# A change to a kernel

A Trainium2 kernel in Tile for eight cores. Each change is traced through the code before it is run; then its result is given, and at the end why.

## The inputs

From the reference program:

~~~python
D_MODEL = 1024
BATCH = 1
SEQ = 1024
DEPTH = 1
CONV_CH = D_MODEL // 2
CONV_WIDTH = 31
DA_HEADS = 4
DA_HEAD_DIM = 64
DA_V_DIM = 2 * DA_HEAD_DIM
ATTN_W = DA_HEADS * DA_V_DIM
N_BRANCH = 2
COL_CONV = 2 * CONV_CH
COL_Q = DA_HEADS * 2 * DA_HEAD_DIM
COL_K = DA_HEADS * 2 * DA_HEAD_DIM
COL_V = ATTN_W
COL_GATE = N_BRANCH * D_MODEL
IN_COLS = COL_CONV + COL_Q + COL_K + COL_V + COL_GATE
N_GROUPS = 4
EXPERTS_PER_GROUP = 8
N_EXPERTS = N_GROUPS * EXPERTS_PER_GROUP
TOP_K_IN_GROUP = 2
D_EXPERT = D_MODEL // 2
Q_BLOCK = 128
ROW_BLOCK = 128
EPS = 1e-6
kernel_name = "hybrid_conv_diffattn_hmoe_block"
_drawn_inputs = setup_float32
def setup_float32(seed: int = 0) -> dict:
    key = jax.random.key(0)
    ks = jax.random.split(key, 26)
    f32 = jnp.float32
    def nrm(k, shape, scale):
        return jax.random.normal(k, shape, f32) * scale
    L, D, C = DEPTH, D_MODEL, CONV_CH
    return {
        "x": nrm(ks[0], (BATCH, SEQ, D), 1.0),
        "attn_norm_g": 1.0 + nrm(ks[1], (L, D), 0.05),
        "w_in": nrm(ks[2], (L, D, IN_COLS), D ** -0.5),
        "conv_dw_w": nrm(ks[3], (L, CONV_WIDTH, C), CONV_WIDTH ** -0.5),
        "conv_dw_b": nrm(ks[4], (L, C), 0.02),
        "conv_ln_g": 1.0 + nrm(ks[5], (L, C), 0.05),
        "conv_ln_b": nrm(ks[6], (L, C), 0.02),
        "w_conv_out": nrm(ks[7], (L, C, D), C ** -0.5),
        "q_norm_g": 1.0 + nrm(ks[8], (L, DA_HEAD_DIM), 0.05),
        "k_norm_g": 1.0 + nrm(ks[9], (L, DA_HEAD_DIM), 0.05),
        "lambda_q1": nrm(ks[10], (L, DA_HEAD_DIM), 0.1),
        "lambda_k1": nrm(ks[11], (L, DA_HEAD_DIM), 0.1),
        "lambda_q2": nrm(ks[12], (L, DA_HEAD_DIM), 0.1),
        "lambda_k2": nrm(ks[13], (L, DA_HEAD_DIM), 0.1),
        "subln_g": 1.0 + nrm(ks[14], (L, DA_V_DIM), 0.05),
        "w_attn_out": nrm(ks[15], (L, ATTN_W, D), ATTN_W ** -0.5),
        "w_out": nrm(ks[16], (L, D, D), D ** -0.5),
        "ffn_norm_g": 1.0 + nrm(ks[17], (L, D), 0.05),
        "w_router_group": nrm(ks[18], (L, D, N_GROUPS), D ** -0.5),
        "b_router_group": nrm(ks[19], (L, N_GROUPS), 0.01),
        "w_router_expert": nrm(ks[20], (L, D, N_EXPERTS), D ** -0.5),
        "b_router_expert": nrm(ks[21], (L, N_EXPERTS), 0.01),
        "w_gate_e": nrm(ks[22], (L, N_EXPERTS, D, D_EXPERT), D ** -0.5),
        "w_up_e": nrm(ks[23], (L, N_EXPERTS, D, D_EXPERT), D ** -0.5),
        "w_down_e": nrm(ks[24], (L, N_EXPERTS, D_EXPERT, D), D_EXPERT ** -0.5),
    }
def setup_float32(seed=0):
    import zlib
    import numpy as np
    out = dict(_drawn_inputs(seed))
    spreads = {}
    factors = {'conv_ln_b': 3.378, 'lambda_q1': 4.68, 'b_router_group': 5.086, 'b_router_expert': 4.785}
    for name, (base, spread) in spreads.items():
        noise = np.random.default_rng([zlib.crc32(name.encode()), seed]).standard_normal(out[name].shape)
        drawn = base * np.exp(spread * noise) if base else spread * noise
        out[name] = __import__('jax').numpy.asarray(drawn.astype(out[name].dtype))
    for name, factor in factors.items():
        out[name] = (out[name] * factor).astype(out[name].dtype)
    return out
def setup_inputs():
    return {k: jnp.asarray(v).astype(jnp.bfloat16) for k, v in setup_float32(0).items()}
~~~

## The kernel

This version passes the check below.

~~~python
from contextlib import ExitStack
import concourse.bass as bass
from concourse import mybir
from concourse.libnrt import CoreAddress, get_dma_mask_from_physical
from concourse.masks import make_identity
from concourse.replica_groups import logical_to_physical_core_id
BF = mybir.dt.bfloat16
F32 = mybir.dt.float32
I32 = mybir.dt.int32
U32 = mybir.dt.uint32
A = mybir.ActivationFunctionType
OP = mybir.AluOpType
AX = mybir.AxisListType
ET = mybir.EngineType
G8 = [list(range(8))]
EPS = 1e-6
NB = 8
CAP = 64
LOOPS = 3
def input_shard_spec():
    e = ("core_a", "core_b", "hbm")
    return {
        "w_gate_e": (None, e, None, None),
        "w_up_e": (None, e, None, None),
        "w_down_e": (None, e, None, None),
        "conv_dw_w": (None, None, e),
        "conv_dw_b": (None, e),
    }
def kernel(tc, ins, outs):
    nc = tc.nc
    pid = nc.sync.partition_id()
    V, S, PE, PL = nc.vector, nc.scalar, nc.tensor, nc.gpsimd
    with (
        tc.sbuf_pool(name="const", bufs=1) as cp,
        tc.sbuf_pool(name="big", bufs=1) as bp,
        tc.sbuf_pool(name="wts", bufs=1) as wp,
        tc.sbuf_pool(name="work", bufs=2) as wk,
        tc.psum_pool(name="ps", bufs=1) as pp,
        tc.tile_pool(name="dram", bufs=1, space=bass.MemoryType.DRAM) as dp,
        tc.manual_schedule(engines={ET.PE, ET.Activation, ET.DVE, ET.Pool, ET.SP}),
    ):
        def bank(shape, tag, bufs, dt=F32):
            return pp.tile(shape, dt, name="ps_" + tag, tag=tag, bufs=bufs)
        ident = cp.tile([128, 128], BF, name="ident")
        make_identity(nc, ident[:])
        ones = cp.tile([128, 128], BF, name="ones")
        V.memset(ones[:], 1.0)
        tri = cp.tile([128, 128], BF, name="tri")
        PL.affine_select(out=tri[:], in_=ones[:], pattern=[[1, 128]], compare_op=OP.is_ge,
                         fill=0.0, base=0, channel_multiplier=-1)
        stri = cp.tile([128, 128], BF, name="stri")
        PL.affine_select(out=stri[:], in_=ones[:], pattern=[[1, 128]], compare_op=OP.is_ge,
                         fill=0.0, base=-1, channel_multiplier=-1)
        negh = cp.tile([128, 16], F32, name="negh")
        V.memset(negh[:], -0.5)
        iota1 = cp.tile([128, 128], F32, name="iota1")
        PL.iota(iota1[:], [[1, 128]], base=1, channel_multiplier=0, allow_small_or_imprecise_dtypes=True)
        iota1b = cp.tile([128, 128], BF, name="iota1b")
        V.tensor_copy(iota1b[:], iota1[:])
        V.memset(iota1b[:,64:128],9999.0)
        pcol = cp.tile([128, 1], F32, name="pcol")
        PL.iota(pcol[:], [[0, 1]], base=0, channel_multiplier=1, allow_small_or_imprecise_dtypes=True)
        w_in = ins["w_in"][0]
        xin = ins["x"][0]
        xs = [bp.tile([128, 1024], BF, name=f"x{b}", offset=b * 2048) for b in range(NB)]
        wall = bp.tile([128, 8, 384], BF, name="wall", offset=32768)
        wgt = bp.tile([128, 8, 256], BF, name="wgt", offset=38912)
        def wcol(off, n):
            return w_in[:, bass.ds(off, n)].rearrange("(k p) f -> p k f", p=128)
        def ldx(b):
            nc.sync.dma_start(out=xs[b][:], in_=xin[b * 128:(b + 1) * 128, :])
        rowa = cp.tile([8, 128], BF, name="rowa")
        S.dma_start(out=rowa[:], in_=ins["attn_norm_g"][0].rearrange("(k p) -> k p", p=128))
        rows = cp.tile([32, 128], BF, name="rows")
        V.memset(rows[:], 0.0)
        cw = cp.tile([32, 128], BF, name="cw")
        V.memset(cw[:], 0.0)
        ldx(0)
        ldx(1)
        nc.sync.dma_start(out=wall[:, :, 0:64], in_=wcol(1024 + pid * 64, 64))
        nc.sync.dma_start(out=wall[:, :, 64:128], in_=wcol(1536 + pid * 64, 64))
        nc.sync.dma_start(out=wall[:, :, 320:384], in_=wcol(512 + pid * 64, 64))
        nc.sync.dma_start(out=wall[:, :, 128:192], in_=wcol(pid * 64, 64))
        nc.sync.dma_start(out=wall[:, :, 192:320], in_=wcol(2048 + (pid // 2) * 128, 128))
        for b in range(2, 8):
            ldx(b)
        bc = cp.tile([128, 6, 64], BF, name="bc")
        dwb = cp.tile([128, 64], BF, name="dwb")
        br = cp.tile([128, 40], BF, name="br")
        V.memset(br[:, 4:8], -1e30)
        for i, n in enumerate(["q_norm_g", "k_norm_g"]):
            PL.dma_start(out=bc[:, i, :], in_=ins[n][0].partition_broadcast(128))
        PL.dma_start(out=cw[0:31, 0:64], in_=ins["conv_dw_w"][0])
        PL.dma_start(out=cw[1:31, 64:128], in_=ins["conv_dw_w"][0, 0:30, :])
        lng = wp.tile([128, 512], BF, name="lng")
        lnb = wp.tile([128, 512], BF, name="lnb")
        def late_loads():
            PL.dma_start(out=dwb[:], in_=ins["conv_dw_b"][0].partition_broadcast(128))
            PL.dma_start(out=rows[8:16, :], in_=ins["ffn_norm_g"][0].rearrange("(k p) -> k p", p=128))
            PL.dma_start(out=lng[:], in_=ins["conv_ln_g"][0].partition_broadcast(128))
            PL.dma_start(out=lnb[:], in_=ins["conv_ln_b"][0].partition_broadcast(128))
            PL.dma_start(out=rows[24:25, :], in_=ins["subln_g"][:, :])
            for i, n in enumerate(["lambda_q1", "lambda_k1", "lambda_q2", "lambda_k2"]):
                PL.dma_start(out=bc[:, 2 + i, :], in_=ins[n][0].partition_broadcast(128))
            PL.dma_start(out=br[:, 0:4], in_=ins["b_router_group"][0].partition_broadcast(128))
            PL.dma_start(out=br[:, 8:40], in_=ins["b_router_expert"][0].partition_broadcast(128))
        nc.sync.dma_start(out=wgt[:], in_=wcol(2560 + pid * 256, 256))
        xo = wp.tile([128, 1024], BF, name="xo")
        nc.sync.dma_start(out=xo[:], in_=xin[bass.ds(pid * 128, 128), :])
        wco = bp.tile([128, 4, 1024], BF, name="wco", offset=98304)
        nc.sync.dma_start(out=wco[:], in_=ins["w_conv_out"][0].rearrange("(k p) f -> p k f", p=128))
        wao = bp.tile([128, 4, 1024], BF, name="wao", offset=106496)
        nc.sync.dma_start(out=wao[:], in_=ins["w_attn_out"][0].rearrange("(k p) f -> p k f", p=128))
        wout = bp.tile([128, 8, 1024], BF, name="wout", offset=114688)
        nc.sync.dma_start(out=wout[:], in_=ins["w_out"][0].rearrange("(k p) f -> p k f", p=128))
        wr = wp.tile([128, 8, 40], BF, name="wr")
        PL.memset(wr[:, :, 4:8], 0.0)
        nc.sync.dma_start(out=wr[:, :, 0:4], in_=ins["w_router_group"][0].rearrange("(k p) f -> p k f", p=128))
        nc.sync.dma_start(out=wr[:, :, 8:40], in_=ins["w_router_expert"][0].rearrange("(k p) f -> p k f", p=128))
        GO = {0: (48, 56, 64), 1: (72, 80, 88), 2: (40, 32, 24), 3: (0, 8, 16)}
        weg, weu, wed = {}, {}, {}
        yd = [dp.tile([1152, 512], BF, name=f"yd{hf}") for hf in range(2)]
        def ld_e(w, e, gate=True):
            o = GO[e][w] * 1024
            if w < 2:
                t = (weg, weu)[w][e] = bp.tile([128, 8, 512], BF, name=f"w{w}e{e}", offset=o)
                src = ins[("w_gate_e", "w_up_e")[w]][0, e]
            else:
                t = wed[e] = bp.tile([128, 4, 1024], BF, name=f"w{w}e{e}", offset=o)
                src = ins["w_down_e"][0, e]
            if gate:
                V.memset(t[0:1, 0, 0:1], 0.0)
            nc.sync.dma_start(out=t[:], in_=src.rearrange("(k p) f -> p k f", p=128))
        def ld_z(hf):
            nc.sync.dma_start(out=yd[hf][0:1024, :].rearrange("(b p) f -> p b f", p=128),
                              in_=zero[:].unsqueeze(1).to_broadcast([128, 8, 512]))
        def rsq(out, ssq, n, scale):
            t = wk.tile([128, n], F32, name="rsq_t", tag=f"rsq{n}")
            PL.tensor_scalar(out=t[:], in0=ssq, scalar1=scale, scalar2=EPS, op0=OP.mult, op1=OP.add)
            PL.tensor_tensor(out=out, in0=t[:], in1=negh[:, 0:n], op=OP.pow)
        gat = cp.tile([128, 8], F32, name="gat")
        pt = bank([128, 8], "t", 2, BF)
        PE.transpose(pt[:], rowa[:], ident[0:8, 0:8])
        V.tensor_copy(gat[:], pt[:])
        def late_consts():
            pt = bank([128, 32], "t", 2, BF)
            PE.transpose(pt[:], rows[:], ident[0:32, 0:32])
            V.tensor_copy(gcol[:], pt[:])
            V.tensor_scalar_mul(subg[:], gcol[:, 24:25], 0.8)
        gcol = cp.tile([128, 32], F32, name="gcol")
        wrf = wp.tile([128, 8, 40], F32, name="wrf")
        identf = cp.tile([128, 128], F32, name="identf")
        vals = wp.tile([128, 8, 2, 4, 2], BF, name="vals")
        def wr_consts():
            late_consts()
            for k in range(8):
                V.tensor_scalar_mul(wrf[:, k, :], wr[:, k, :], gcol[:, 8 + k:9 + k])
            V.tensor_copy(identf[:], ident[:])
            V.tensor_copy(vals[:, :, 0, :, 0], pcol[:].unsqueeze(2).to_broadcast([128, 8, 4]))
            for b in range(8):
                V.memset(vals[:, b, 1, :, 0], 128.0 * (b + 1))
        def lam_consts():
            V.tensor_tensor(out=lp[:], in0=bc[:, 2:6:2, :], in1=bc[:, 3:6:2, :], op=OP.mult)
            V.tensor_reduce(out=ls[:], in_=lp[:], axis=AX.X, op=OP.add)
            S.activation(le[:], ls[:], A.Exp)
            V.tensor_tensor(out=nlam[:], in0=le[:, 1:2], in1=le[:, 0:1], op=OP.subtract)
            V.tensor_scalar_add(nlam[:], nlam[:], -0.2)
        subg = cp.tile([128, 1], F32, name="subg")
        cwt = cp.tile([128, 32], F32, name="cwt")
        wd = cp.tile([128, 16, 64], BF, name="wd")
        id2 = cp.tile([128, 64], BF, name="id2")
        def conv_consts():
            pt2 = bank([128, 32], "t", 2, BF)
            PE.transpose(pt2[:], cw[:], ident[0:32, 0:32])
            V.tensor_copy(cwt[:], pt2[:])
            V.tensor_copy(id2[0:64, :], ident[0:64, 0:64])
            V.tensor_copy(id2[64:128, :], ident[64:128, 64:128])
            for i in range(16):
                j = 30 - 2 * i
                V.tensor_scalar(out=wd[:, i, :], in0=id2[:], scalar1=cwt[:, j:j + 1], scalar2=0.5,
                                op0=OP.mult, op1=OP.mult)
        gqk = cp.tile([128, 64], F32, name="gqk")
        gqe = cp.tile([128, 64], F32, name="gqe")
        gmax = cp.tile([128, 1], F32, name="gmax")
        nbound = cp.tile([128, 1], F32, name="nbound")
        ibound = cp.tile([128, 1], I32, name="ibound")
        def qk_consts():
            V.scalar_tensor_tensor(out=gqk[:], in0=bc[:, 0, :], scalar=0.125, in1=bc[:, 1, :], op0=OP.mult, op1=OP.mult)
            V.tensor_scalar_mul(gqe[:], gqk[:], EPS ** -0.5)
            V.tensor_reduce(out=gmax[:], in_=gqk[:], axis=AX.X, op=OP.max, apply_absolute_value=True)
            V.tensor_scalar_mul(nbound[:], gmax[:], -64.0)
            V.tensor_scalar(out=ibound[:], in0=gmax[:], scalar1=64.0, scalar2=1e6, op0=OP.mult, op1=OP.min)
        lp = cp.tile([128, 2, 64], F32, name="lp")
        ls = cp.tile([128, 2], F32, name="ls")
        le = cp.tile([128, 2], F32, name="le")
        nlam = cp.tile([128, 1], F32, name="nlam")
        hT = bp.tile([128, 8, 1024], BF, name="hT", offset=16384)
        qkT = wp.tile([64, NB, 2, 128], BF, name="qkT", tag="tqk")
        va = wp.tile([128, NB, 193], BF, name="va", tag="tva")
        V.memset(va[:, :, 192:193], 1.0)
        y2 = wp.tile([128, 33 + 1024], BF, name="y2", tag="ty")
        V.memset(y2[:, 0:33], 0.0)
        osend = bp.tile([128, NB, 128], F32, name="osend", offset=0)
        csend = wp.tile([128, NB, 64], BF, name="csend")
        gsend = bp.tile([128, NB, 256], BF, name="gsend", offset=43008)
        ssx = cp.tile([128, 8], F32, name="ssx")
        msx = cp.tile([128, 8], F32, name="msx")
        rx = cp.tile([128, 8], F32, name="rx")
        ssq = cp.tile([128, 16], F32, name="ssq")
        rqk = cp.tile([128, 16], F32, name="rqk")
        cps = bank([128, NB, 64], "c", 1)
        pj = {}
        prs = {}
        ths = {}
        def st_t(b):
            p = bank([128, 8, 128], "t", 2, BF)
            for k in range(8):
                PE.transpose(p[:, k, :], xs[b][:, k * 128:(k + 1) * 128], ident[:])
            V.tensor_tensor(out=hT[:, :, b * 128:(b + 1) * 128], in0=p[:],
                            in1=gat[:].unsqueeze(2).to_broadcast([128, 8, 128]), op=OP.mult)
            junk = wk.tile([128, 1024], BF, name="junk", tag="ba")
            c = slice(b, b + 1)
            S.activation(junk[:], xs[b][:], A.Square, scale=0.03125, accum_out=ssx[:, c])
            PL.tensor_scalar(out=msx[:, c], in0=ssx[:, c], scalar1=EPS, scalar2=None, op0=OP.add)
            PL.tensor_tensor(out=rx[:, c], in0=msx[:, c], in1=negh[:, 0:1], op=OP.pow)
        def st_p(b):
            p = bank([128, 384], "m", 2)
            pj[b] = p
            for k in range(8):
                PE.matmul(p[:], hT[:, k, b * 128:(b + 1) * 128], wall[:, k, :], start=(k == 0), stop=(k == 7))
            sq = wk.tile([128, 128], BF, name="sq")
            for i in range(2):
                S.activation(sq[:, i * 64:(i + 1) * 64], p[:, i * 64:(i + 1) * 64], A.Square, scale=0.125 * EPS ** -0.5,
                             accum_out=ssq[:, 2 * b + i:2 * b + i + 1])
            c = slice(2 * b, 2 * b + 2)
            t = wk.tile([128, 2], F32, name="tqk")
            PL.tensor_scalar(out=t[:], in0=ssq[:, c], scalar1=msx[:, b:b + 1], scalar2=None, op0=OP.add)
            PL.tensor_tensor(out=rqk[:, c], in0=t[:], in1=negh[:, 0:2], op=OP.pow)
            th = wk.tile([128, 64], BF, name="th")
            S.activation(th[:], p[:, 320:384], A.Tanh, scale=rx[:, b:b + 1])
            S.mul(va[:, b, 0:192], p[:, 128:320], rx[:, b:b + 1])
            ths[b] = th
        def st_c(b):
            p = pj.pop(b)
            th = ths.pop(b)
            yy = wk.tile([128, 2, 64], BF, name="yy")
            V.scalar_tensor_tensor(out=yy[:], in0=th[:].unsqueeze(1).to_broadcast([128, 2, 64]), scalar=1.0,
                                   in1=va[:, b, 0:64].unsqueeze(1).to_broadcast([128, 2, 64]), op0=OP.add, op1=OP.mult)
            qk = wk.tile([128, 2, 64], BF, name="qk")
            V.scalar_tensor_tensor(out=qk[:, 0, :], in0=p[:, 0:64], scalar=rqk[:, 2 * b:2 * b + 1], in1=gqe[:],
                                   op0=OP.mult, op1=OP.mult)
            V.tensor_scalar(out=qk[:, 1, :], in0=p[:, 64:128], scalar1=rqk[:, 2 * b + 1:2 * b + 2],
                            scalar2=EPS ** -0.5, op0=OP.mult, op1=OP.mult)
            p2 = bank([128, 3, 128], "t", 2, BF)
            PE.transpose(p2[:, 2, :], yy[:].rearrange("p a c -> p (a c)"), ident[:])
            PE.transpose(p2[0:64, 0, :], qk[:, 0, :], ident[:])
            PE.transpose(p2[0:64, 1, :], qk[:, 1, :], ident[:])
            V.tensor_copy(qkT[:, b, :, :], p2[0:64, 0:2, :])
            V.tensor_copy(y2[0:64, 32 + b * 128:160 + b * 128], p2[0:64, 2, :])
            V.tensor_copy(y2[64:128, 33 + b * 128:161 + b * 128], p2[64:128, 2, :])
        def st_s(b):
            pr = wk.tile([128, NB, 128], BF, name="pr", tag="pr")
            prs[b] = pr
            for g in range(0, b + 1, 4):
                n = min(4, b + 1 - g)
                s = bank([128, 4, 128], "s", 2)
                for j in range(n):
                    PE.matmul(s[:, j, :], qkT[:, g + j, 1, :], qkT[:, b, 0, :], start=True, stop=True)
                S.activation(pr[:, g:g + n, :], s[:, 0:n, :], A.Exp, bias=nbound[:])
            V.tensor_tensor(out=pr[:, b, :], in0=pr[:, b, :], in1=tri[:], op=OP.mult)
        def st_o(b, osend, tag="o", bufs=1):
            pr = prs.pop(b)
            o = bank([128, 129], tag, bufs)
            for kb in range(b + 1):
                PE.matmul(o[:], pr[:, kb, :], va[:, kb, 64:193], start=(kb == 0), stop=(kb == b))
            rl = wk.tile([128, 1], F32, name="rl")
            V.reciprocal(rl[:], o[:, 128:129])
            V.tensor_scalar_mul(osend[:, b, :], o[:, 0:128], rl[:])
        def st_v(b):
            for i in range(16):
                c0 = 32 + b * 128 - 2 * i
                PE.matmul(cps[:, b, :], y2[:, c0:c0 + 128], wd[:, i, :], start=(i == 0), stop=(i == 15),
                          skip_group_check=True)
        def st_g(b):
            p = bank([128, 256], "m", 2)
            for k in range(8):
                PE.matmul(p[:], hT[:, k, b * 128:(b + 1) * 128], wgt[:, k, :], start=(k == 0), stop=(k == 7))
            S.activation(gsend[:, b, :], p[:], A.Tanh, scale=rx[:, b:b + 1])
        crecv = wp.tile([128, 8, 64], BF, name="crecv")
        orecv = wp.tile([128, 8, 128], F32, name="orecv", tag="to")
        grecv = wp.tile([128, 8, 256], BF, name="grecv")
        wl = wp.tile([128, 8, 4], F32, name="wl")
        h2d = dp.tile([1024, 1024], BF, name="h2d")
        es = ExitStack()
        cc = es.enter_context(tc.collective(replica_groups=G8, sems=7, shared_outs=[crecv[:], orecv[:], grecv[:], wl[:], h2d[:]]))
        def exchange(i, out, in_, **pattern):
            inc = cc.remote_dma_broadcast_einops(out, in_, remote_sem=cc.sems[i], **pattern)
            cc.wait_inc(cc.sems[i], inc, acquire=[out])
        st_t(0)
        st_t(1)
        conv_consts()
        V.tensor_scalar_mul(wall[:, :, 320:384], wall[:, :, 320:384], 0.5)
        qk_consts()
        late_loads()
        for i in range(9):
            if i < 8:
                st_p(i)
            if i >= 1:
                st_c(i - 1)
            if i + 2 < 8:
                st_t(i + 2)
            if i >= 2:
                st_o(i - 2, osend)
            if i >= 1:
                st_s(i - 1)
                st_v(i - 1)
            if i == 5:
                V.tensor_scalar_mul(wgt[:], wgt[:], 0.5)
                st_g(0)
            if 3 <= i <= 7:
                ld_e(*((0, 0), (1, 0), (2, 0), (0, 1), (1, 1))[i - 3])
            if i == 6:
                wr_consts()
                bound = nc.values_load(ibound[0:1, 0:1], engines=[ET.PE, ET.Activation, ET.DVE, ET.Pool],
                                       min_val=0, max_val=1000000)
        V.tensor_tensor(out=csend[:], in0=cps[:], in1=dwb[:].unsqueeze(1).to_broadcast([128, NB, 64]), op=OP.add)
        exchange(0, crecv[:], csend[:], rearrange="R p S c -> S p R c")
        st_o(7, osend)
        exchange(1, orecv[:], osend[:], rearrange="R p S c -> S p R c")
        iota8 = cp.tile([128, 4, 8], F32, name="iota8")
        PL.iota(iota8[:], [[1, 4], [0, 8]], base=0, channel_multiplier=0, allow_small_or_imprecise_dtypes=True)
        iota32 = cp.tile([128, 32], F32, name="iota32")
        PL.iota(iota32[:], [[1, 32]], base=0, channel_multiplier=0, allow_small_or_imprecise_dtypes=True)
        dump = cp.tile([128, 4], F32, name="dump")
        PL.iota(dump[:], [[0, 4]], base=1152, channel_multiplier=1, allow_small_or_imprecise_dtypes=True)
        lam_consts()
        ld_e(2, 1)
        for b in range(1, 4):
            st_g(b)
        cr = crecv[:].rearrange("p r c -> p (r c)")
        st = wk.tile([128, 6], F32, name="st")
        V.bn_stats(st[:], cr)
        mv = wk.tile([128, 2], F32, name="mv")
        V.bn_aggr(mv[:], st[:])
        rc = wk.tile([128, 1], F32, name="rc")
        rsq(rc[:], mv[:, 1:2], 1, 1.0)
        cg = wk.tile([128, 512], F32, name="cg", tag="fb", bufs=1)
        V.scalar_tensor_tensor(out=cg[:], in0=cr, scalar=mv[:, 0:1], in1=lng[:], op0=OP.subtract, op1=OP.mult)
        so = wk.tile([128, 4], F32, name="so")
        ro = wk.tile([128, 4], F32, name="ro")
        on = wk.tile([128, 4, 128], BF, name="on", bufs=1)
        aT = wp.tile([128, 4, 128], BF, name="aT")
        od = wk.tile([128, 4, 128], F32, name="od", tag="fa")
        od2 = wk.tile([128, 4, 128], F32, name="od2", tag="fa")
        def at_diff(od, od2):
            V.scalar_tensor_tensor(out=od, in0=orecv[:, 1:8:2, :], scalar=nlam[:], in1=orecv[:, 0:8:2, :],
                                   op0=OP.mult, op1=OP.add)
            S.activation(od2, od, A.Square)
        def at_rms(od2):
            V.tensor_reduce(out=so[:], in_=od2, axis=AX.X, op=OP.add)
            rsq(ro[:], so[:], 4, 1.0 / 128)
        def at_norm(od):
            for k in range(4):
                V.tensor_scalar_mul(on[:, k, :], od[:, k, :], ro[:, k:k + 1])
        def at_t():
            pa = bank([128, 4, 128], "t", 2, BF)
            for k in range(4):
                PE.transpose(pa[:, k, :], on[:, k, :], ident[:])
            V.tensor_scalar_mul(aT[:], pa[:], subg[:])
        at_diff(od[:], od2[:])
        cz = wk.tile([128, 512], BF, name="cz", tag="tg", bufs=2)
        V.scalar_tensor_tensor(out=cz[:], in0=cg[:], scalar=rc[:], in1=lnb[:], op0=OP.mult, op1=OP.add)
        ct = wk.tile([128, 512], BF, name="ct", tag="tg", bufs=2)
        S.activation(ct[:], cz[:], A.Tanh, scale=0.5)
        at_rms(od2[:])
        cn = wk.tile([128, 512], BF, name="cn", bufs=1)
        V.scalar_tensor_tensor(out=cn[:], in0=ct[:], scalar=1.0, in1=cz[:], op0=OP.add, op1=OP.mult)
        for b in range(4, 8):
            st_g(b)
        exchange(2, grecv[:], gsend[:], rearrange="R p S c -> S p R c")
        for e, w in ((2, 0), (2, 1), (2, 2), (3, 0)):
            ld_e(w, e, gate=False)
        xe = []
        for e in range(4):
            xe.append(wp.tile([128, 1024], BF, name=f"xe{e}"))
            PL.memset(xe[e][:], 0.0)
        pc = bank([128, 4, 128], "t", 2, BF)
        for k in range(4):
            PE.transpose(pc[:, k, :], cn[:, k * 128:(k + 1) * 128], ident[:])
        cT = wp.tile([128, 4, 128], BF, name="cT")
        S.copy(cT[:], pc[:])
        at_norm(od)
        gv = grecv[:].rearrange("p r c -> p (r c)")
        mg = wp.tile([128, 1024], BF, name="mg")
        mT = wp.tile([128, 8, 128], BF, name="mT", tag="tva")
        sco = bp.tile([128, 1024], F32, name="sco", offset=8192)
        pro = bp.tile([128, 1024], BF, name="pro", offset=12288)
        prT = bp.tile([128, 8, 128], BF, name="prT", offset=14336)
        osend2 = bp.tile([128, NB, 128], F32, name="osend2", offset=16384)
        smax = cp.tile([128, 1], F32, name="smax")
        with tc.If(bound > 40):
            for b in range(8):
                n = (b + 1) * 128
                for g in range(0, b + 1, 4):
                    c = slice(g * 128, min(n, g * 128 + 512))
                    s = bank([128, 512], "m", 2)
                    for j in range(g, min(b + 1, g + 4)):
                        PE.matmul(s[:, (j - g) * 128:(j - g + 1) * 128], qkT[:, b, 0, :], qkT[:, j, 1, :],
                                  start=True, stop=True)
                    V.tensor_copy(sco[:, c], s[:, 0:c.stop - c.start])
                PL.affine_select(out=sco[:, n - 128:n], in_=sco[:, n - 128:n], pattern=[[-1, 128]],
                                 compare_op=OP.is_ge, fill=-1e30, base=0, channel_multiplier=1)
                V.tensor_reduce(out=smax[:], in_=sco[:, 0:n], axis=AX.X, op=OP.max)
                V.tensor_scalar_mul(smax[:], smax[:], -1.0)
                S.activation(pro[:, 0:n], sco[:, 0:n], A.Exp, bias=smax[:])
                pt = bank([128, 8, 128], "t", 2, BF)
                for j in range(b + 1):
                    PE.transpose(pt[:, j, :], pro[:, j * 128:(j + 1) * 128], ident[:])
                V.tensor_copy(prT[:, 0:b + 1, :], pt[:, 0:b + 1, :])
                prs[b] = prT
                st_o(b, osend2, "t", 2)
            exchange(6, orecv[:], osend2[:], rearrange="R p S c -> S p R c")
            so4 = sco[:].rearrange("p (h k f) -> p h k f", h=2, k=4)
            at_diff(so4[:, 0], so4[:, 1])
            at_rms(so4[:, 1])
            at_norm(so4[:, 0])
        pc2 = [bank([128, 512], "s", 2) for hf in range(2)]
        pa2 = [bank([128, 512], "co"[1 - hf], 1) for hf in range(2)]
        def conv_mm(hf):
            for k in range(4):
                PE.matmul(pc2[hf][:], cT[:, k, :], wco[:, k, hf * 512:(hf + 1) * 512], start=(k == 0), stop=(k == 3))
        def attn_mm(hf):
            for k in range(4):
                PE.matmul(pa2[hf][:], aT[:, k, :], wao[:, k, hf * 512:(hf + 1) * 512], start=(k == 0), stop=(k == 3))
        conv_mm(0)
        at_t()
        conv_mm(1)
        attn_mm(0)
        attn_mm(1)
        m0s = [None, None]
        def merge_c(hf):
            m0s[hf] = wk.tile([128, 512], F32, name="m0", tag="fa")
            V.scalar_tensor_tensor(out=m0s[hf][:], in0=gv[:, hf * 512:(hf + 1) * 512], scalar=1.0, in1=pc2[hf][:],
                                   op0=OP.add, op1=OP.mult)
        merge_c(0)
        px = [bank([128, 512], "m", 2) for hf in range(2)]
        def out_mm(hf, k0, k1):
            for k in range(k0, k1):
                PE.matmul(px[hf][:], mT[:, k, :], wout[:, k, hf * 512:(hf + 1) * 512], start=(k == 0), stop=(k == 7))
        for hf in range(2):
            sl = slice(hf * 512, (hf + 1) * 512)
            if hf:
                merge_c(1)
            m1 = wk.tile([128, 512], F32, name="m1", tag="fb", bufs=1)
            V.scalar_tensor_tensor(out=m1[:], in0=gv[:, 1024 + hf * 512:1024 + (hf + 1) * 512], scalar=1.0,
                                   in1=pa2[hf][:], op0=OP.add, op1=OP.mult)
            V.scalar_tensor_tensor(out=mg[:, sl], in0=m0s[hf][:], scalar=0.5, in1=m1[:], op0=OP.mult, op1=OP.add)
            pm = bank([128, 4, 128], "t", 2, BF)
            for k in range(4):
                PE.transpose(pm[:, k, :], mg[:, hf * 512 + k * 128:hf * 512 + (k + 1) * 128], ident[:])
            S.copy(mT[:, hf * 4:hf * 4 + 4, :], pm[:])
            out_mm(0, hf * 4, hf * 4 + 4)
            if hf == 0:
                out_mm(1, 0, 4)
        x2 = wp.tile([128, 1024], F32, name="x2", tag="to")
        s2 = wk.tile([128, 2], F32, name="s2")
        junk2 = wk.tile([128, 1024], BF, name="junk2", tag="ba")
        h2T = wp.tile([128, 8, 128], F32, name="h2T", tag="tqk")
        s2t = wk.tile([128, 1], F32, name="s2t")
        r2 = wk.tile([128, 1], F32, name="r2")
        pl = bank([128, 40], "o", 1)
        ph = []
        def out_x2(hf):
            sl = slice(hf * 512, (hf + 1) * 512)
            V.scalar_tensor_tensor(out=x2[:, sl], in0=px[hf][:], scalar=0.5, in1=xo[:, sl], op0=OP.mult, op1=OP.add)
            S.activation(junk2[:, sl], x2[:, sl], A.Square, scale=0.03125, accum_out=s2[:, hf:hf + 1])
        def x2_t(q):
            ph.append(bank([128, 4, 128], "s", 2, F32))
            for k in range(4):
                PE.transpose(ph[q][:, k, :], x2[:, (q * 4 + k) * 128:(q * 4 + k + 1) * 128], identf[:])
        def logit_mm(q):
            for k in range(4 * q, 4 * q + 4):
                PE.matmul(pl[:], h2T[:, k, :], wrf[:, k, :], start=(k == 0), stop=(k == 7))
        out_x2(0)
        out_mm(1, 4, 8)
        x2_t(0)
        out_x2(1)
        V.tensor_copy(h2T[:, 0:4, :], ph[0][:])
        PL.tensor_scalar(out=s2t[:], in0=s2[:, 0:1], scalar1=s2[:, 1:2], scalar2=EPS, op0=OP.add, op1=OP.add)
        PL.tensor_tensor(out=r2[:], in0=s2t[:], in1=negh[:, 0:1], op=OP.pow)
        x2_t(1)
        S.copy(h2T[:, 4:6, :], ph[1][:, 0:2, :])
        V.tensor_copy(h2T[:, 6:8, :], ph[1][:, 2:4, :])
        logit_mm(0)
        logit_mm(1)
        h2 = wp.tile([128, 1024], BF, name="h2", tag="ty")
        for hf in range(2):
            V.tensor_scalar_mul(h2[:, hf * 512:(hf + 1) * 512], x2[:, hf * 512:(hf + 1) * 512], r2[:])
        def gather_h2(hf):
            exchange(3 + 2 * hf, h2d[:, hf * 512:(hf + 1) * 512], h2[:, hf * 512:(hf + 1) * 512],
                     repeat="R p f -> S (R p) f")
        gather_h2(0)
        lg = wp.tile([128, 40], F32, name="lg")
        V.scalar_tensor_tensor(out=lg[:], in0=pl[:], scalar=r2[:], in1=br[:], op0=OP.mult, op1=OP.add)
        gm = wk.tile([128, 8], F32, name="gm")
        V.max(gm[:], lg[:, 0:8])
        gi = wk.tile([128, 8], U32, name="gi")
        V.max_index(gi[:], gm[:], lg[:, 0:8])
        gif = wk.tile([128, 1], F32, name="gif")
        V.tensor_copy(gif[:], gi[:, 0:1])
        mk = wk.tile([128, 32], F32, name="mk")
        V.tensor_scalar(out=mk[:], in0=iota8[:].rearrange("p a b -> p (a b)"), scalar1=gif[:], scalar2=-1e30,
                        op0=OP.not_equal, op1=OP.mult)
        le2 = wk.tile([128, 32], F32, name="le2")
        V.tensor_tensor(out=le2[:], in0=mk[:], in1=lg[:, 8:40], op=OP.add)
        em = wk.tile([128, 8], F32, name="em")
        V.max(em[:], le2[:])
        nm = wk.tile([128, 1], F32, name="nm")
        PL.tensor_scalar(out=nm[:], in0=gm[:, 0:1], scalar1=-1.0, scalar2=None, op0=OP.mult)
        e2 = wk.tile([128, 1], F32, name="e2")
        S.activation(e2[:], em[:, 0:1], A.Exp, scale=-1.0, bias=em[:, 1:2])
        ge = wk.tile([128, 4], F32, name="ge")
        gs = wk.tile([128, 1], F32, name="gs")
        S.activation(ge[:], lg[:, 0:4], A.Exp, bias=nm[:], accum_out=gs[:])
        ei = wk.tile([128, 8], U32, name="ei")
        V.max_index(ei[:], em[:], le2[:])
        eif = wk.tile([128, 2], F32, name="eif")
        V.tensor_copy(eif[:], ei[:, 0:2])
        den = wk.tile([128, 1], F32, name="den")
        wb = wk.tile([128, 32], F32, name="wb")
        wa = wk.tile([128, 32], F32, name="wa")
        w1 = wk.tile([128, 1], F32, name="w1")
        V.tensor_scalar(out=wb[:], in0=iota32[:], scalar1=eif[:, 1:2], scalar2=e2[:], op0=OP.is_equal, op1=OP.mult)
        V.scalar_tensor_tensor(out=den[:], in0=e2[:], scalar=1.0, in1=gs[:], op0=OP.add, op1=OP.mult)
        V.scalar_tensor_tensor(out=wa[:], in0=iota32[:], scalar=eif[:, 0:1], in1=wb[:], op0=OP.is_equal, op1=OP.add)
        V.reciprocal(w1[:], den[:])
        wsd = wp.tile([128, 8, 4], F32, name="wsd")
        V.tensor_scalar_mul(wsd[:].rearrange("p a b -> p (a b)"), wa[:], w1[:])
        exchange(4, wl[:], wsd[:], rearrange="R p S c -> S p R c")
        gather_h2(1)
        es.close()
        rs = [bp.tile([128, 8, 512], BF, name=f"rs{hf}", offset=98304 + 8192 * hf) for hf in range(2)]
        fin = [bp.tile([128, 8, 512], BF, name=f"fin{hf}", offset=114688 + 8192 * hf) for hf in range(2)]
        m = wk.tile([128, 8, 4], BF, name="m")
        V.tensor_scalar(out=m[:], in0=wl[:], scalar1=0.0, scalar2=None, op0=OP.is_gt)
        pq = bank([128, 36], "m", 2)
        PE.matmul(pq[:, 0:32], stri[:], m[:].rearrange("p a b -> p (a b)"), start=True, stop=False, skip_group_check=True)
        for j in range(1, 8):
            PE.matmul(pq[:, 4 * j:32], ones[:], m[:].rearrange("p a b -> p (a b)")[:, 0:32 - 4 * j], start=False,
                      stop=(j == 7), skip_group_check=True)
        for b in range(8):
            PE.matmul(pq[:, 32:36], ones[:], m[:, b, :], start=False, stop=(b == 7), skip_group_check=True)
        V.tensor_copy(vals[:, :, 0, :, 1], wl[:])
        V.tensor_tensor(out=vals[:, :, 1, :, 1], in0=wl[:], in1=vals[:, :, 0, :, 1], op=OP.subtract)
        pos = wp.tile([128, 32], F32, name="pos")
        V.scalar_tensor_tensor(out=pos[:], in0=pq[:, 0:32], scalar=1.0, in1=m[:].rearrange("p a b -> p (a b)"),
                               op0=OP.add, op1=OP.mult)
        most = wp.tile([128, 5], I32, name="most")
        ids = wp.tile([128, 4], I32, name="ids")
        emp = wp.tile([128, 4], F32, name="emp")
        sid = wp.tile([128, 4], I32, name="sid")
        wsl = wp.tile([128, 4], F32, name="wsl")
        si = wp.tile([128, 4, 2], F32, name="si")
        ohs = {}
        def ex_oh(e):
            oh = ohs[e] = wk.tile([128, 8, 128], BF, name="oh", tag="ba")
            for b in range(8):
                V.tensor_scalar(out=oh[:, b, :], in0=iota1b[:], scalar1=pos[:, b * 4 + e:b * 4 + e + 1], scalar2=None,
                                op0=OP.is_equal)
        def ex_ids(e, c, ids, si):
            oh = ohs.pop(e)
            pi = bank([128, 2], "co"[e % 2], 1)
            for b in range(8):
                for h in range(2):
                    PE.matmul(pi[:], oh[:, b, :], vals[:, b, h, e, :], start=(b == 0 and h == 0), stop=(b == 7 and h == 1))
            V.tensor_scalar_add(ids[:, c:c + 1], pi[:, 0:1], -128.0)
            V.tensor_copy(si[:, c, :], pi[:])
            PL.indirect_dma_start(out=xe[e][:], out_offset=None, in_=h2d[:],
                                  in_offset=bass.IndirectOffsetOnAxis(ap=ids[:, c:c + 1].bitcast(U32), axis=0),
                                  bounds_check=1023, oob_is_err=False)
        xts = {}
        hids = {}
        def ex_t(e):
            pe_ = bank([128, 8, 128], "t", 2, BF)
            for k in range(8):
                PE.transpose(pe_[:, k, :], xe[e][:, k * 128:(k + 1) * 128], ident[:])
            return pe_
        def ex_x(e, pe_=None):
            pe_ = pe_ or ex_t(e)
            xts[e] = wk.tile([128, 8, 128], BF, name="xT", tag="bb")
            V.tensor_tensor(out=xts[e][:], in0=pe_[:], in1=gcol[:, 8:16].unsqueeze(2).to_broadcast([128, 8, 128]),
                            op=OP.mult)
        pgs = {}
        def ex_g(e):
            pg = pgs[e] = bank([128, 4, 128], "m", 2)
            for f in range(4):
                for k in range(8):
                    PE.matmul(pg[:, f, :], weg[e][:, k, f * 128:(f + 1) * 128], xts[e][:, k, :], start=(k == 0), stop=(k == 7))
        def ex_u(e, first=True):
            xT, pg = xts.pop(e), pgs.pop(e)
            pu = bank([128, 4, 128], "s", 2)
            for f in range(4):
                for k in range(8):
                    PE.matmul(pu[:, f, :], weu[e][:, k, f * 128:(f + 1) * 128], xT[:, k, :], start=(k == 0), stop=(k == 7))
            tg = wk.tile([128, 4, 128], BF, name="tg")
            S.activation(tg[:], pg[:], A.Tanh, scale=0.5)
            sg = wk.tile([128, 4, 128], F32, name="sg", tag="fa")
            V.scalar_tensor_tensor(out=sg[:], in0=tg[:], scalar=1.0, in1=pg[:], op0=OP.add, op1=OP.mult)
            hids[e] = wp.tile([128, 4, 128], BF, name=f"hid{e}") if first else wk.tile([128, 4, 128], BF, name="hidx", tag="tg")
            V.tensor_tensor(out=hids[e][:], in0=sg[:], in1=pu[:], op=OP.mult)
        def ex_d(e, hf, c, sid, wsl):
            py = bank([128, 512], "co"[hf], 1)
            for f in range(4):
                PE.matmul(py[:], hids[e][:, f, :], wed[e][:, f, hf * 512:(hf + 1) * 512], start=(f == 0), stop=(f == 3))
            ye = wk.tile([128, 512], BF, name="ye", tag="pr")
            S.mul(ye[:], py[:], wsl[:, c:c + 1])
            PL.indirect_dma_start(out=yd[hf][:],
                                  out_offset=bass.IndirectOffsetOnAxis(ap=sid[:, c:c + 1].bitcast(U32), axis=0),
                                  in_=ye[:], in_offset=None, bounds_check=1151, oob_is_err=True, compute_op=OP.add)
        def ex_slots(si, sid, wsl, dump):
            V.scalar_tensor_tensor(out=emp[:, 0:si.shape[1]], in0=si[:, :, 0], scalar=0.0, in1=dump, op0=OP.is_equal, op1=OP.mult)
            V.scalar_tensor_tensor(out=sid[:], in0=si[:, :, 0], scalar=-128.0, in1=emp[:, 0:si.shape[1]], op0=OP.add, op1=OP.add)
            V.tensor_scalar_mul(wsl[:], si[:, :, 1], 0.5)
        ex_oh(0)
        ex_ids(0, 0, ids, si)
        V.tensor_copy(most[:, 1:5], pq[:, 32:36])
        V.tensor_reduce(out=most[:, 0:1], in_=pq[:, 32:36], axis=AX.X, op=OP.max)
        ex_oh(1)
        ex_ids(1, 1, ids, si)
        ex_oh(2)
        ex_ids(2, 2, ids, si)
        ex_x(0)
        ex_oh(3)
        ex_ids(3, 3, ids, si)
        zero = wp.tile([128, 512], BF, name="zero")
        V.memset(zero[:], 0.0)
        for hf in range(2):
            ld_z(hf)
        for w in range(1, 3):
            ld_e(w, 3)
        ex_g(0)
        ex_slots(si, sid, wsl, dump[:])
        ex_x(1)
        ex_u(0)
        for e in range(1, 4):
            ex_g(e)
            ex_d(e - 1, 0, e - 1, sid, wsl)
            ex_d(e - 1, 1, e - 1, sid, wsl)
            if e < 3:
                ex_x(e + 1)
            if e == 3:
                full = nc.values_load(most[0:1, 0:1], engines=[ET.PE, ET.Activation, ET.DVE, ET.Pool],
                                      min_val=0, max_val=1024)
            ex_u(e)
            if e < 3:
                V.memset(fin[e - 1][:], 0.0)
        es = ExitStack()
        cc = es.enter_context(tc.collective(replica_groups=G8, sems=4, shared_outs=[rs[0][:], rs[1][:], fin[0][:], fin[1][:]]))
        four = [ET.PE, ET.Activation, ET.DVE, ET.Pool]
        idx = wp.tile([128, 1], I32, name="idx")
        six = wp.tile([128, 1, 2], F32, name="six")
        sidx = wp.tile([128, 1], I32, name="sidx")
        wslx = wp.tile([128, 1], F32, name="wslx")
        def count(i):
            return nc.values_load(most[0:1, i:i + 1], engines=four, min_val=0, max_val=1024)
        with tc.If(full > CAP):
            for e in range(4):
                ce = count(1 + e)
                for i in range(1, LOOPS):
                    with tc.If(ce > CAP * i):
                        V.tensor_scalar_add(pos[:, e:32:4], pos[:, e:32:4], -float(CAP))
                        ex_oh(e)
                        ex_ids(e, 0, idx, six)
                        ex_slots(six, sidx, wslx, dump[:, 0:1])
                        ex_x(e)
                        ex_g(e)
                        hid = hids.pop(e)
                        ex_u(e, first=False)
                        ex_d(e, 0, 0, sidx, wslx)
                        ex_d(e, 1, 0, sidx, wslx)
                        hids[e] = hid
        ex_d(3, 0, 3, sid, wsl)
        ex_d(3, 1, 3, sid, wsl)
        def push(hf):
            exchange(hf, rs[hf][:], yd[hf][0:1024, :], rearrange="R (S p) f -> S p R f")
        def total(hf):
            pz = bank([128, 512], "m", 2)
            for r in range(8):
                PE.matmul(pz[:], ident[:], rs[hf][:, r, :], start=(r == 0), stop=(r == 7))
            V.tensor_tensor(out=fin[hf][:, 0, :], in0=pz[:], in1=x2[:, hf * 512:(hf + 1) * 512], op=OP.add)
        push(0)
        push(1)
        total(0)
        total(1)
        for arm in tc.SwitchCoreId([ET.Pool]):
            rank = arm.logical % 8
            def hop(src, dst):
                at = [logical_to_physical_core_id(arm.logical - rank + r, arm.node_id_4) for r in (src, dst)]
                to = CoreAddress.from_physical(at[1])
                return to.pnc, to.rid, get_dma_mask_from_physical(*at)
            for hf in range(2):
                if rank:
                    pnc, rid, mask = hop(rank, 0)
                    cc.remote_dma(fin[hf][:, rank, :], fin[hf][:, 0, :], remote_sem=cc.sems[2 + hf], pid=pnc,
                                  routing_id=rid, dma_engine_mask=mask)
                else:
                    total_inc = sum(bin(hop(r, 0)[2]).count("1") for r in range(1, 8))
                    cc.wait_inc(cc.sems[2 + hf], total_inc, acquire=[fin[hf][:]])
        es.close()
        for hf in range(2):
            nc.sync.dma_start(out=outs[0][0, :, hf * 512:(hf + 1) * 512].rearrange("(r p) f -> p r f", p=128),
                              in_=fin[hf][:])
~~~

## The check

Each version is built for the chip and then run in the instruction-level simulator with its race detector on. The run must end, and the outputs must be finite and agree with the reference within bounds. A version can fail by a data race, a semaphore race, a deadlock, NaN or inf, wrong values, a read of memory that it has not written, or a refusal by the build. The simulator fills memory that was never written with NaN and refuses most reads of bytes that still belong to an earlier tile. Tile gives a tile its slot at its first write; tiles of one tag take their slots in the order in which the code first writes them, while other ready work may be reordered; a deadlock over slots is found when the kernel is built. The race detector takes semaphore waits and drains, with what follows from them, as order. Queue order serves between TensorE's matmuls and transposes, except in the row-tile case below; on another engine it does not order a compute instruction's write after an earlier compute instruction's read, whatever the distance. It also counts as data races, when nothing orders them, two engines on one PSUM bank and 32-partition quadrant, reads included; two matmuls from different row tiles of one tiling mode into one bank and quadrant; and two Pool instructions in which different Q7 cores both read or both write the same 16 partitions, the cores being counted from each operand's start partition. A wait on an engine's compute instruction covers its earlier compute instructions. Most reads of SBUF or PSUM bytes last written under another tensor's name are refused, padding included.

## Change 1, to the kernel above

~~~diff
--- before.py
+++ after.py
@@ -15,8 +15,8 @@
 G8 = [list(range(8))]
 EPS = 1e-6
 NB = 8
-CAP = 64
-LOOPS = 3
+CAP = 128
+LOOPS = 8
 def input_shard_spec():
     e = ("core_a", "core_b", "hbm")
     return {
@@ -57,7 +57,6 @@
         PL.iota(iota1[:], [[1, 128]], base=1, channel_multiplier=0, allow_small_or_imprecise_dtypes=True)
         iota1b = cp.tile([128, 128], BF, name="iota1b")
         V.tensor_copy(iota1b[:], iota1[:])
-        V.memset(iota1b[:,64:128],9999.0)
         pcol = cp.tile([128, 1], F32, name="pcol")
         PL.iota(pcol[:], [[0, 1]], base=0, channel_multiplier=1, allow_small_or_imprecise_dtypes=True)
         w_in = ins["w_in"][0]
@@ -398,7 +397,7 @@
         prT = bp.tile([128, 8, 128], BF, name="prT", offset=14336)
         osend2 = bp.tile([128, NB, 128], F32, name="osend2", offset=16384)
         smax = cp.tile([128, 1], F32, name="smax")
-        with tc.If(bound > 40):
+        with tc.If(bound >= 0):
             for b in range(8):
                 n = (b + 1) * 128
                 for g in range(0, b + 1, 4):
~~~

### Trace

1. Hunks in order.
   - `CAP = 128`, `LOOPS = 8`: thresholds, and the trip count of `for i in range(1, LOOPS)`.
   - `V.memset(iota1b[:,64:128],9999.0)` goes, so `iota1b` holds 1..128.
   - `tc.If(bound >= 0)`: `sco`, `pro`, `prT`, `osend2`, `smax`, PSUM tags "m" and "t", `cc.sems[6]`, and a second write of `orecv` and `on`.

2. Slots. `oh` compares bf16 1..128 with `pos`; integers up to 256 are exact in bf16. Unselected `pos` is 0 and matches nothing. An empty slot has si 0, so sid = 1152+p-128 = 1024+p, at most 1151, within `bounds_check=1151`. A used slot gives 128(b+1)+p-128. Indices are distinct within each scatter. Empty `ids` = -128 is huge as U32, so the gather skips it and `xe` keeps its memset zeros. Sound.

3. Does overflow still cover every count? Trips i=1, 4, 7 test ce > 128, 512, 896, each subtracting 128 from `pos`. The last covers positions 897..1024, and `max_val=1024`. Each trip takes one `oh`, `xT`, `sg`, and two `ye`; all are consumed within the trip, and `hid` is put back. 28 bodies instead of 8 hold no extra live slot. With about 64 tokens per expert expected, the outer `If` is probably skipped; then `ex_d(3, ...)` uses the first-pass `hids[3]`. Closed.

4. The condition. `ibound` is 64·max|gqk|, capped at 1e6, hence nonnegative: the branch is always taken. `q_norm_g` and `k_norm_g` are common to all cores, so all eight enter and none misses `sems[6]`. `sems=7` includes index 6. How the builder lowers `>=` is not printed; nothing shown rejects it.

5. Overlays, in bytes: `sco` 8192–12288, `pro` 12288–14336, `prT` 14336–16384, `osend2` 16384–20480. Loads issued just before the branch are `w0e3` 0–8192, `w2e2` 24576–32768, `w1e2` 32768–40960, `w0e2` 40960–49152: disjoint. Old owners are `xs[4..7]` and `hT`, last used by `st_t` and `st_g(7)`, both earlier. `w1e3` and `w2e3` come after, gated. `qkT` and `va` are live: `h2T` and `mT` are first written after the branch. Closed.

6. The loop. b=0: n=128, one matmul, copy `sco[:,0:128]`. b=4: g=0 fills 0:512, g=4 fills 512:640. b=7: 1024 columns. The product is q rows by k columns, with the same scaling as `st_s`. The select keeps p-f >= 0, which is causal, and runs on Pool in SBUF. `smax` is negated as Exp bias. `pro` is written 0:n, transposed j<=b; `prT[:,0:b+1]` is copied, and `st_o` reads exactly kb<=b. No unwritten bytes are read. Column 128 of `o` is the sum, through the ones column of `va`. The fp32 `s` tile is 2048 bytes, `pt` 2048, `o` 516: one bank each. Pools "m" and "t" rotate two slots with readers inside the loop, so no cycle appears. The Trainium skill's PSUM page requires engines on one bank and quadrant to be kept apart; here matmul, then DVE copy, are data dependencies on a tile owning its bank.

7. Can a fast core's exchange 6 overwrite `orecv` while a slow core still reads it in the first `at_diff`? On the slow core DVE writes `od`, ACT's Square waits for it, and ACT then runs the tanh of `st_g(4..7)` in the manually scheduled order. Its `exchange(2, ...)` sends `gsend`, thus after the read. The fast core executes `cc.wait_inc` for sems[2] in exchange 2 before exchange 6. The engine of that wait is not printed; the Pool arm at the end suggests the Pool queue, on which the select in the branch also follows. So the reading is ordered before the write. Exchange 1 data were waited on before `at_diff`. Closed on the printed order, with some residual risk.

8. After arrival, `at_diff(so4[:, 0], so4[:, 1])` views 1024 floats as 2×4×128: legal. It overwrites `sco` after the last Exp read it, a tracked dependency. `at_norm` rewrites `on`; `at_t` runs afterwards. `x2`, on `orecv`'s tag, is written later still. `on` is thus the same quantity computed with an exact maximum, and softmax is invariant to that shift.

9. Weighing: slot arithmetic and coverage hold, and the newly run branch is complete and numerically equivalent. The riskiest access is the second remote write into `orecv`, closed by the wait in `exchange(2, ...)` following each core's `at_diff`. A pass is forecast.

Verdict before the run: it passes the check (chance of passing: 80 in 100).

### Result

The version failed with a data race.

~~~text
concourse.bass_interp.WorkerRaceCondition: Worker process crashed during simulation: 1 (exit code 1), 2 (exit code 1), 3 (exit code 1), 4 (exit code 1), 5 (exit code 1), 6 (exit code 1), 7 (exit code 1), 8 (exit code 1)
Worker 1 raised bass_rust.RaceCondition: Multi-core race on orecv_225: prior op issued by core 0, current op issued by core 5 (detected on core 0)
WRITE(orecv_225) without proper synchronization with prior op READ(orecv_225) which is core 0 DVE instruction #150, but this WRITE is only synchronized with core 0 DVE instructions through #141.
Prior Instruction I-1020 : DVE TensorScalarPtr wait:S[DMAHOSTGEN2_88]>=16 out=[dt.float32@od_1018_set:[[512, 128], [1, 512]]] in=[dt.float32@orecv_225_set+128:[[1024, 128], [256, 4], [1, 128]], dt.float32@nlam_208_set:[[1, 128], [1, 1]], dt.float32@orecv_225_set:[[1024, 128], [256, 4], [1, 128]]] op0=AluOpType.mult reverse0=False op1=AluOpType.add reverse1=False apply_transpose=False is_tensor_scalar_addr=False is_scalar_tensor_tensor=True is_tensor_tensor_scan=False negate_second_output=False  update:S[DVE_88]++1 layer=timed_kernel
Current Instruction I-1337 :  PL RemoteDMABroadcastHostgenTriggerAnt wait:S[monotonic_255]>=R[Pool_monotonic_255_cnt] out=[dt.float32@orecv_225_set:[[1024, 128], [1, 1024]]] in=[dt.float32@osend2_1106_set:[[1024, 128], [1, 1024]]] contiguous_bytes=512 remote_sem=107 remote_sem_name=collective_6_88 local_sem_update=SyncUpdate(sync_type='semaphore', id=129, ant_name='DMAHOSTGEN0_88', update_mode='sem-add-imm', update_value=16, update_reg=None) src_stride_d=512 src_stride_i=262144 src_stride_j=0 dst_stride_s=512 dst_stride_i=262144 dst_stride_j=0 dim_i=128 dim_j=1 dst_shared=False cce=0 cce_dtype [cut]
Prior Instruction Traceback:
File "kernel.py", line 369, in kernel
at_diff(od[:], od2[:])
File "kernel.py", line 355, in at_diff
V.scalar_tensor_tensor(out=od, in0=orecv[:, 1:8:2, :], scalar=nlam[:], in1=orecv[:, 0:8:2, :],
F
~~~

## Trying a fix

Step 7 named this race but closed it wrongly. Its READ, core 0's DVE #150, is the first `at_diff`; its WRITE, I-1337 on core 5, is exchange 6 into `orecv`, which `bound >= 0` now always runs. `cc.wait_inc` in exchange 2 only declares a count and holds no Pool send, so order ends at #141, `osend` of `st_o(7)`. Blocking there supplies it.

~~~diff
--- before.py
+++ after.py
@@ -295,5 +295,5 @@
         def exchange(i, out, in_, **pattern):
             inc = cc.remote_dma_broadcast_einops(out, in_, remote_sem=cc.sems[i], **pattern)
-            cc.wait_inc(cc.sems[i], inc, acquire=[out])
+            cc.wait_inc(cc.sems[i], inc, acquire=[out], block_collective=(i == 2))
         st_t(0)
         st_t(1)
~~~

Each core sends `gsend` after ACT's `st_g(7)`, hence after its Square waited for #150. Blocking on all 16 counts of sems[2] thus puts every peer's `at_diff` before exchange 6. No cycle arises: every send of exchange 2 precedes its core's wait. No bytes are added. Open risks are the pairing of `block_collective` with `acquire`, and a second fault in the rest of the branch, which has not yet run to its end. Chance of passing: 80 in 100.

The patched version passed the check.

The run confirms that holding Pool at exchange 2 orders the reported pair, and that the newly run branch passes; the patched version was not run on a chip. The patch cures the fault and keeps the whole change. It orders more than the reported pair: Pool's later work, the `xe` memsets and the branch's `affine_select` included, also waits for every peer's `gsend`.

## Why change 1 failed

A plain `cc.wait_inc` executes nothing; it makes this core's later uses of the buffers in `acquire=` wait, here those of `grecv`, and its first reader, `merge_c(0)`, comes after the branch. Before the change, `bound > 40` protected these lines: with gains near 1 the bound is about 10, so the second send never ran.

On a chip likely only the checker objects: both cores wait for exchange 1 before their first `at_diff`, and core 5 then computes eight attention blocks before sending, though that margin is timing and not an order.

The trace in hindsight. Step 7 asked the right question about the right pair, then placed the wait on the Pool queue without checking that it executes there. The call named a buffer and passed no `block_collective=True`. Listing the readers of `gv` shows `merge_c` as the first, after the `If`. Listing what exchange 6 sends shows only local products of `qkT`, `va` and `sco`.

Half of step 7 holds, and the patched version rests on it: the `gsend` transfer does follow the slow core's read. What was missing was a receiver that waits for it before sending again. Step 9 repeats the error as the pass's closing line. Step 4 rightly found that the branch is always taken on all cores; the slot and byte sums hold. Step 2's remark that `xe` keeps its zeros is true of the first pass only: in an overflow trip a skipped slot keeps the row of an earlier gather, and its weight of 0 in `wslx` makes that harmless.

To carry over. When a change makes a second broadcast into an already-read receive buffer run, find a wait that the sender really executes and that follows every peer's read; a plain `cc.wait_inc` with `acquire=` on another buffer executes nothing and does not by itself hold that broadcast.
